# A change to a kernel

A Trainium2 kernel in Tile. Each change is traced through the code before it is run; then its result is given, and at the end why.

## The inputs

From the reference program:

~~~python
D_MODEL = 2048
BATCH = 1
SEQ = 256
DEPTH = 1
CHUNK = 64
PLE_DIM = 256
D_CONV = D_MODEL
CONV_WIDTH = 3
RET_HEADS = 8
RET_DK = D_MODEL // RET_HEADS
RET_DV = 2 * RET_DK
RET_QK = RET_HEADS * RET_DK
RET_V = RET_HEADS * RET_DV
D_FF = -(-8 * D_MODEL // (3 * 256)) * 256
ROPE_BASE = 10000.0
EPS = 1e-6
SPLITS = (D_CONV, D_CONV, D_CONV, RET_QK, RET_QK, RET_V, RET_V, D_MODEL, D_MODEL)
N_IN = sum(SPLITS)
kernel_name = "hybrid_shortconv_retention_block"
_first_inputs = setup_inputs
_narrow_inputs = setup_inputs
_drawn_inputs = setup_inputs
def setup_inputs(seed: int = 0) -> dict:
    key = jax.random.key(seed)
    ks = jax.random.split(key, 18)
    f32 = jnp.float32
    def w(k, shape, fan_in):
        return jax.random.normal(k, shape, f32) * (fan_in ** -0.5)
    def gain(k, shape):
        return 1.0 + 0.01 * jax.random.normal(k, shape, f32)
    return {
        "x": jax.random.normal(ks[0], (BATCH, SEQ, D_MODEL), f32),
        "p": jax.random.normal(ks[1], (DEPTH, BATCH, SEQ, PLE_DIM), f32),
        "g_mix": gain(ks[2], (DEPTH, D_MODEL)),
        "w_in": w(ks[3], (DEPTH, D_MODEL, N_IN), D_MODEL),
        "conv_w": w(ks[4], (DEPTH, CONV_WIDTH, D_CONV), CONV_WIDTH),
        "w_conv_out": w(ks[5], (DEPTH, D_CONV, D_MODEL), D_CONV),
        "g_ret": gain(ks[6], (DEPTH, RET_V)),
        "w_ret_out": w(ks[7], (DEPTH, RET_V, D_MODEL), RET_V),
        "w_o": w(ks[8], (DEPTH, D_MODEL, D_MODEL), D_MODEL),
        "g_ffn": gain(ks[9], (DEPTH, D_MODEL)),
        "w_ffn_in": w(ks[10], (DEPTH, D_MODEL, 2 * D_FF), D_MODEL),
        "w_ffn_out": w(ks[11], (DEPTH, D_FF, D_MODEL), D_FF),
        "g_ple": gain(ks[12], (DEPTH, D_MODEL)),
        "w_ple_gate": w(ks[13], (DEPTH, D_MODEL, D_MODEL), D_MODEL),
        "w_ple_proj": w(ks[14], (DEPTH, PLE_DIM, D_MODEL), PLE_DIM),
        "g_final": gain(ks[15], (D_MODEL,)),
    }
def setup_inputs(seed=0):
    import zlib
    import numpy as np
    out = dict(_first_inputs(seed))
    spreads = {}
    factors = {}
    for name, (base, spread) in spreads.items():
        noise = np.random.default_rng([zlib.crc32(name.encode()), seed]).standard_normal(out[name].shape)
        drawn = base * np.exp(spread * noise) if base else spread * noise
        out[name] = __import__('jax').numpy.asarray(drawn.astype(out[name].dtype))
    for name, factor in factors.items():
        out[name] = (out[name] * factor).astype(out[name].dtype)
    return out
def setup_inputs(seed=0):
    out = dict(_narrow_inputs(seed))
    wider = {'g_mix': 6.05, 'g_ret': 12.0, 'g_ffn': 10.32, 'g_ple': 12.0, 'g_final': 6.19}
    for name, times in wider.items():
        mean = out[name].mean()
        out[name] = (mean + times * (out[name] - mean)).astype(out[name].dtype)
    return out
def setup_inputs(seed=0):
    import zlib
    import numpy as np
    out = dict(_drawn_inputs(seed))
    spreads = {}
    factors = {'g_ple': 3.283}
    for name, (base, spread) in spreads.items():
        noise = np.random.default_rng([zlib.crc32(name.encode()), seed]).standard_normal(out[name].shape)
        drawn = base * np.exp(spread * noise) if base else spread * noise
        out[name] = __import__('jax').numpy.asarray(drawn.astype(out[name].dtype))
    for name, factor in factors.items():
        out[name] = (out[name] * factor).astype(out[name].dtype)
    return out
~~~

## The kernel

This version passes the check below. Parts that the changes do not touch are left out, as marked.

~~~python
from contextlib import ExitStack
from functools import partial
import numpy as np
import concourse.bass as bass
import concourse.tile as tile
from concourse import mybir
from concourse._compat import with_exitstack
from concourse.masks import make_identity
F32 = mybir.dt.float32
F32R = mybir.dt.float32r
AF = mybir.ActivationFunctionType
ALU = mybir.AluOpType
P = 128
D = 2048
S = 256
NT = S // P
PLE = 256
HEADS = 8
DK = 256
DV = 512
CHUNK = 64
D_FF = 5632
EPS = 1e-6
# ... lines 24 to 29 stand in the diff
C_RG = C_RV + HEADS * DV
C_GC = C_RG + HEADS * DV
C_GR = C_GC + D
G_MIX, G_FFN, G_PLE, G_CONV, G_RET = 0, 16, 32, 48, 96
def shape_constants():
    f32 = np.float32
    half = DK // 2
    inv = np.power(f32(ROPE_BASE), -np.arange(half, dtype=f32) / f32(half)).astype(f32)
    ang = np.arange(S, dtype=f32)[:, None] * inv[None, :]
    rope = np.stack([np.cos(ang), np.sin(ang)], axis=1).astype(f32)
    gamma = 1.0 - 2.0 ** (-5.0 - np.arange(HEADS))
    n, m = np.arange(S)[None, :], np.arange(S)[:, None]
# ... lines 42 to 46 left out
def block_kernel(
    ctx: ExitStack,
    tc: tile.TileContext,
    x: bass.AP,
    p: bass.AP,
    g_mix: bass.AP,
    w_in: bass.AP,
    conv_w: bass.AP,
    w_conv_out: bass.AP,
    g_ret: bass.AP,
    w_ret_out: bass.AP,
    w_o: bass.AP,
    g_ffn: bass.AP,
    w_ffn_in: bass.AP,
    w_ffn_out: bass.AP,
    g_ple: bass.AP,
    w_ple_gate: bass.AP,
    w_ple_proj: bass.AP,
    g_final: bass.AP,
    rope: bass.AP,
    masks: bass.AP,
    out: bass.AP,
):
# ... lines 70 to 87 stand in the diff
    def group_done():
        for item in waiting:
            item[0] -= 1
        while waiting and min(item[0] for item in waiting) <= 0:
            i = next(i for i, item in enumerate(waiting) if item[0] <= 0)
            waiting.pop(i)[1]()
    gains = const.tile([P, P], F32, name="gains")
    gains_in = small.tile([P, P], F32, name="gains_in", bufs=1)
    mix_in = small.tile([G_FFN, P], F32, name="mix_in", bufs=1)
# ... lines 97 to 101 left out
    warm = small.tile([P, NT], F32, name="warm", bufs=1)
    nc.scalar.activation(out=warm, in_=minus_half, func=AF.Sigmoid)
    warm_ps = aux("warm_ps")
    for i in range(16):
        nc.tensor.transpose(out=warm_ps[:, 0, :P], in_=ident, identity=ident)
    def transposed(src, j0, name):
        pt = aux(name)
        for t in range(NT):
            for j in range(2):
                nc.tensor.transpose(
                    out=pt[:, j, t * P : (t + 1) * P],
                    in_=src[:, t, (j0 + j) * P : (j0 + j + 1) * P],
# ... lines 114 to 120 stand in the diff
        for j0 in range(0, nk, 2):
            pt = transposed(src, j0, f"{name}_t{j0}")
            if gain is None:
                nc.scalar.copy(out=hi[:, j0 : j0 + 2, :], in_=pt)
                nc.vector.tensor_tensor(
                    out=lo[:, j0 : j0 + 2, :], in0=pt, in1=hi[:, j0 : j0 + 2, :].bitcast(F32), op=ALU.subtract
                )
            else:
                for j in range(2):
                    g = gains[:, gain + j0 + j : gain + j0 + j + 1]
                    nc.scalar.activation(out=hi[:, j0 + j, :], in_=pt[:, j, :], func=AF.Copy, scale=g)
                    nc.vector.scalar_tensor_tensor(
                        out=lo[:, j0 + j, :],
                        in0=pt[:, j, :],
                        scalar=g,
                        in1=hi[:, j0 + j, :].bitcast(F32),
# ... lines 137 to 143 stand in the diff
            at, jn = 0, min(step, kn - j)
            for w, c0, cn in pieces:
                nc.sync.dma_start(
                    out=raw[:, j : j + jn, at : at + cn],
                    in_=w[(k0 + j) * P : (k0 + j + jn) * P, c0 : c0 + cn].rearrange("(c p) n -> p c n", p=P),
# ... lines 149 to 160 stand in the diff
        return parts
    def products(ps, left, right, t, first, last):
        (xh, xl), (wh, wl) = left, right
        ts = slice(t * P, (t + 1) * P)
        nc.tensor.matmul(out=ps, lhsT=xh[:, ts], rhs=wh, start=first, stop=False)
# ... lines 166 to 172 stand in the diff
            kn = min(KG, nk - k0)
            raw = load(pieces, k0, kn, name) if loaded is None else loaded[k0 // KG]
            parts = split(raw, kn, name)
            for j in range(kn):
                for t in range(NT):
                    products(ps[t], lhs[k0 + j], parts[j], t, k0 + j == 0, k0 + j == nk - 1)
            group_done()
        return ps
    def rsqrt(r, var, scale, name, bias=EPS):
        n = r.shape[1]
        v, h, y, e = (
            small.tile([P, NT], F32, tag=f"{name}_{x}", name=f"{name}_{x}")[:, :n] for x in ("v", "h", "y", "e")
        )
        nc.vector.tensor_scalar(out=v, in0=var, scalar1=scale, scalar2=bias, op0=ALU.mult, op1=ALU.add)
        nc.gpsimd.tensor_tensor(out=y, in0=v, in1=minus_half[:, :n], op=ALU.pow)
        nc.vector.tensor_scalar(out=h, in0=v, scalar1=-0.5, scalar2=None, op0=ALU.mult)
        if n == 1:
            nc.vector.scalar_tensor_tensor(out=e, in0=y, scalar=h, in1=y, op0=ALU.mult, op1=ALU.mult)
# ... lines 191 to 194 left out
    class RowScale:
        def __init__(self, name, chunks=D // W):
            self.name = name
            self.parts = const.tile([P, NT, chunks], F32, name=f"{name}_parts")
            self.r = const.tile([P, NT], F32, name=f"{name}_r")
        def add(self, src, n, tiles=range(NT)):
            for t in tiles:
                junk = small.tile([P, W], F32, tag="junk", name="junk", bufs=1)
                nc.scalar.activation(
                    out=junk[:, : src.shape[2]],
                    in_=src[:, t, :],
                    func=AF.Square,
                    accum_out=self.parts[:, t, n : n + 1],
                )
        def done(self):
            s = small.tile([P, NT], F32, tag="ssum", name="ssum")
            nc.vector.reduce_sum(s, self.parts, axis=mybir.AxisListType.X)
            rsqrt(self.r, s, 1.0 / D, "rms")
            return [self.r[:, t : t + 1] for t in range(NT)]
        def so_far(self, t, n):
            s = small.tile([P, 1], F32, tag="part", name="part")
            nc.vector.reduce_sum(s, self.parts[:, t, :n], axis=mybir.AxisListType.X)
            nc.vector.tensor_scalar(out=s, in0=s, scalar1=1.0 / D, scalar2=EPS, op0=ALU.mult, op1=ALU.add)
            return s
# ... lines 219 to 225 stand in the diff
        t = blk([P, NT, W], F32, f"x_in{n}")
        step = W // 2 if n == 0 else W
# ... lines 228 to 241 stand in the diff
    r1 = rows1.done()
    for row, src in (
        (G_FFN, g_ffn),
        (G_PLE, g_ple),
        (G_CONV, conv_w.rearrange("a t d -> a (t d)")),
        (G_RET, g_ret),
    ):
        n = src.shape[1] // P
        nc.sync.dma_start(out=gains_in[row : row + n, :], in_=src[0].rearrange("(c p) -> c p", p=P))
    nc.vector.memset(gains_in[:G_FFN, :], 0.0)
    rope_sb = const.tile([P, NT, 2, DK // 2], F32, name="rope_sb")
    nc.sync.dma_start(out=rope_sb, in_=rope.rearrange("(t p) a f -> p t a f", p=P))
    def ready_gains():
        gains_ps = aux("gains_ps")
# ... lines 256 to 329 stand in the diff
        for i, m in enumerate((1, 0)):
            ms = slice(m * P, (m + 1) * P)
            for d in range(2):
                (qh, ql), (kh, kl) = qkT[d], qkT[2 + d]
                for n, (kk, qq) in enumerate(((kh, qh), (kh, ql), (kl, qh))):
                    nc.tensor.matmul(
                        out=sc[:, i, :], lhsT=kk[:, ms], rhs=qq, start=d == n == 0, stop=d == 1 and n == 2
                    )
        pr = small.tile([P, 3 * P], F32, tag="pr", name=f"pr{h}", bufs=1)
        ph = small.tile([P, 3 * P], F32R, tag="ph", name=f"ph{h}", bufs=1)
        pl = small.tile([P, 3 * P], F32R, tag="pl", name=f"pl{h}", bufs=1)
        nc.vector.tensor_tensor(
            out=pr, in0=sc.rearrange("p a n -> p (a n)")[:, P:], in1=mask, op=ALU.mult
        )
        nc.scalar.copy(out=ph, in_=pr)
        nc.vector.tensor_tensor(out=pl, in0=pr, in1=ph.bitcast(F32), op=ALU.subtract)
        return ph, pl
    def mix_values(h, ph, pl, vh, vl, on):
# ... lines 348 to 354 stand in the diff
                    nc.tensor.matmul(
                        out=o,
                        lhsT=pp[:, bs],
                        rhs=vv[:, m, :],
                        start=i == n == 0,
                        stop=i == len(blocks) - 1 and n == 2,
                    )
            bn = small.tile([P, 6], F32, tag="bn", name="bn")
            nc.vector.bn_stats(out=bn, in_=o)
            nc.vector.bn_aggr(out=stats[:, t, :], in_=bn)
            o_ps.append(o)
        rstd = small.tile([P, NT], F32, tag="rstd", name=f"rstd{h}")
        rsqrt(rstd, stats[:, :, 1], 1.0, "gn")
        for t in range(NT):
            nc.vector.tensor_scalar(
                out=on[:, t, :],
                in0=o_ps[t],
                scalar1=stats[:, t, 0:1],
                scalar2=rstd[:, t : t + 1],
                op0=ALU.subtract,
                op1=ALU.mult,
# ... lines 376 to 389 stand in the diff
            ab = blk([P, 2, 4, P], F32, f"ab{h}_{t}")
            for which in range(2):
                nc.vector.scalar_tensor_tensor(
                    out=ab[:, which],
                    in0=ps[t].rearrange("p (g f) -> p g f", f=P),
                    scalar=r1[t],
                    in1=rope_sb[:, t, which, :].unsqueeze(1).broadcast_to([P, 4, P]),
                    op0=ALU.mult,
                    op1=ALU.mult,
# ... lines 399 to 402 left out
            nc.vector.tensor_tensor(
                out=o4[:, :, 0, :], in0=a4[:, :, 0, :], in1=b4[:, :, 1, :], op=ALU.subtract
            )
            nc.vector.tensor_tensor(out=o4[:, :, 1, :], in0=a4[:, :, 1, :], in1=b4[:, :, 0, :], op=ALU.add)
        qkT = []
        later(2, partial(turn_qk, h, qk, qkT))
        ps = project(hT, D // P, [(w_in[0], C_RV + h * DV, DV)], f"v{h}")
        vh = blk([P, NT, W], F32R, f"vh{h}")
        vl = blk([P, NT, W], F32R, f"vl{h}")
        for t in range(NT):
            nc.scalar.activation(out=vh[:, t, :], in_=ps[t], func=AF.Copy, scale=r1[t])
            nc.vector.scalar_tensor_tensor(
                out=vl[:, t, :],
                in0=ps[t],
                scalar=r1[t],
                in1=vh[:, t, :].bitcast(F32),
                op0=ALU.mult,
# ... lines 420 to 493 stand in the diff
        nc.scalar.activation(out=y[:, t, :], in_=pg, func=AF.Sigmoid, scale=r3[t])
        nc.vector.tensor_tensor(out=y[:, t, :], in0=pp, in1=y[:, t, :], op=ALU.mult)
        nc.vector.tensor_tensor(out=y[:, t, :], in0=y[:, t, :], in1=part[:, t, :], op=ALU.add)
        rows4.add(y, n, [t])
    last = D // W - 1
    for n in range(last):
        pg = project(h3T, D // P, [(w_ple_gate[0], n * W, W)], f"pg{n}")
        if n == 0:
            r3 = rows3.done()
        gf = blk([P, W], F32, f"gf{n}")
        nc.sync.dma_start(out=gf, in_=g_final[n * W : (n + 1) * W].partition_broadcast(P))
        pp = project(pT, PLE // P, [(w_ple_proj[0], n * W, W)], f"pp{n}")
        y = blk([P, NT, W], F32, f"x3_{n}")
        x3.append(y)
        for t in range(NT):
            embed(t, n, pg[t], pp[t], y, x2[n])
            nc.vector.tensor_tensor(out=y[:, t, :], in0=y[:, t, :], in1=gf, op=ALU.mult)
    gf = blk([P, W], F32, f"gf{last}")
    nc.sync.dma_start(out=gf, in_=g_final[last * W :].partition_broadcast(P))
    pp = project(pT, PLE // P, [(w_ple_proj[0], last * W, W)], f"pp{last}")
    parts = []
    for k0 in range(0, D // P, KG):
        raw = load([(w_ple_gate[0], last * W, W)], k0, KG, f"pg{last}_{k0}")
        parts += split(raw, KG, f"pg{last}_{k0}", pool=blk_pool)
    y = blk([P, NT, W], F32, f"x3_{last}")
# ... lines 519 to 525 stand in the diff
            embed(t, last + i, pg, pp[t][:, half], y[:, :, half], x2[last][:, :, half])
            if i == 0:
                s = rows4.so_far(t, last + 1)
        r4 = rows4.done_with(t, last + 1, s)
        ends = [(z, None) for z in x3] + [(y, gf)]
        for n, (z, g) in enumerate(ends):
            z = z[:, t, :]
            if g is not None:
                nc.vector.scalar_tensor_tensor(out=z, in0=z, scalar=r4, in1=g, op0=ALU.mult, op1=ALU.mult)
            elif n == 0:
                nc.vector.tensor_scalar(out=z, in0=z, scalar1=r4, scalar2=None, op0=ALU.mult)
            else:
                nc.scalar.activation(out=z, in_=z, func=AF.Copy, scale=r4)
            nc.sync.dma_start(out=out_v[:, t, n * W : (n + 1) * W], in_=z)
_INS = [
    "x", "p", "g_mix", "w_in", "conv_w", "w_conv_out", "g_ret", "w_ret_out", "w_o",
    "g_ffn", "w_ffn_in", "w_ffn_out", "g_ple", "w_ple_gate", "w_ple_proj", "g_final",
]
def kernel(**inputs):
# ... lines 545 to 550 left out
    for name, value in given:
        a = np.ascontiguousarray(value)
        arrays[f"in_{name}_dram"] = a
        args.append(
            nc.dram_tensor(f"in_{name}_dram", a.shape, mybir.dt.from_np(a.dtype), kind="ExternalInput").ap()
        )
    args.append(nc.dram_tensor("out_0_dram", (1, S, D), F32, kind="ExternalOutput").ap())
# ... lines 558 to 561 left out
~~~

## The check

Each version is built for the chip and then run in the instruction-level simulator with its race detector on. The run must end, and the outputs must be finite and agree with the reference within bounds. A version can fail by a data race, a semaphore race, a deadlock, NaN or inf, wrong values, a read of memory that it has not written, or a refusal by the build. The simulator fills memory that was never written with NaN and refuses most reads of bytes that still belong to an earlier tile. Tile gives a tile its slot at its first write; tiles of one tag take their slots in the order in which the code first writes them, while other ready work may be reordered; a deadlock over slots is found when the kernel is built.

## Change 1, to the kernel above

~~~diff
--- before.py
+++ after.py
@@ -24,6 +24,9 @@
 ROPE_BASE = 10000.0
 W = 512
 KG = 4
+NBLK = 30
+FAST3 = (False, True, False, True, False, True, False, False)
+FAST4 = (False, True, False, True, True, False, True, False)
 C_B, C_C, C_V = 0, D, 2 * D
 C_Q, C_K = 3 * D, 4 * D
 C_RV = 5 * D
@@ -70,18 +73,21 @@
     nc = tc.nc
     PSUM = bass.MemoryType.PSUM
     const = ctx.enter_context(tc.tile_pool(name="const", bufs=1))
-    blk_pool = ctx.enter_context(tc.tile_pool(name="blk", bufs=36))
-    raw_pool = ctx.enter_context(tc.tile_pool(name="raw", bufs=4))
-    split_pool = ctx.enter_context(tc.tile_pool(name="split", bufs=3))
     small = ctx.enter_context(tc.tile_pool(name="small", bufs=2))
-    ps_mm = ctx.enter_context(tc.tile_pool(name="ps_mm", bufs=4, space=PSUM))
-    ps_aux = ctx.enter_context(tc.tile_pool(name="ps_aux", bufs=4, space=PSUM))
+    blk_pool = ctx.enter_context(tc.tile_pool(name="blk", bufs=NBLK))
+    diff_pool = ctx.enter_context(tc.tile_pool(name="diff", bufs=4))
+    raw_pool = ctx.enter_context(tc.tile_pool(name="raw", bufs=3))
+    part_pool = ctx.enter_context(tc.tile_pool(name="part", bufs=6))
+    ps_pool = ctx.enter_context(tc.tile_pool(name="ps", bufs=8, space=PSUM))
+    dram_pool = ctx.enter_context(tc.tile_pool(name="dram", bufs=1, space=bass.MemoryType.DRAM))
     x_v = x[0].rearrange("(t p) n -> p t n", p=P)
     out_v = out[0].rearrange("(t p) n -> p t n", p=P)
     def blk(shape, dtype, name):
         return blk_pool.tile(shape, dtype, tag="blk", name=name)
     def aux(name):
-        return ps_aux.tile([P, 2, S], F32, tag="aux", name=name)
+        return ps_pool.tile([P, 2, S], F32, tag="ps", name=name)
+    def bank(name):
+        return ps_pool.tile([P, W], F32, tag="ps", name=name)
     waiting = []
     def later(groups, fn):
         waiting.append([groups, fn])
@@ -114,7 +120,7 @@
                     identity=ident,
                 )
         return pt
-    def transposed_split(src, name, gain=None, wide=W):
+    def transposed_split(src, name, gain=None, wide=W, forms=None, tiles=None):
         nk = wide // P
         hi = blk([P, nk, S], F32R, f"{name}_hi")
         lo = blk([P, nk, S], F32R, f"{name}_lo")
@@ -137,7 +143,108 @@
                         op0=ALU.mult,
                         op1=ALU.subtract,
                     )
-        return [(hi[:, j, :], lo[:, j, :]) for j in range(nk)]
+        turned = [(hi[:, j, :], lo[:, j, :]) for j in range(nk)]
+        if tiles is not None:
+            tiles.append((hi, lo))
+        if forms is not None:
+            further_forms(hi, lo, *forms, name)
+        return turned
+    t1, t2 = slice(0, P), slice(P, 2 * P)
+    def further_forms(hi, lo, forms, fast, name):
+        stt = nc.vector.scalar_tensor_tensor
+        tt = nc.vector.tensor_tensor
+        for j0 in range(0, hi.shape[1], 2):
+            i = len(forms)
+            if not any(fast[i:]):
+                forms.append(None)
+                continue
+            js = slice(j0, j0 + 2)
+            a = small.tile([P, 2, S], F32, tag="form_a", name=f"{name}_a", bufs=1)
+            tt(out=a, in0=hi[:, js, :].bitcast(F32), in1=lo[:, js, :].bitcast(F32), op=ALU.add)
+            n = 4 if fast[i] else 2
+            mix = small.tile([P, 4, P], F32, tag="form_m", name=f"{name}_m", bufs=1)[:, :n, :]
+            if fast[i]:
+                a11, a12, a21, a22 = a[:, 0, t1], a[:, 1, t1], a[:, 0, t2], a[:, 1, t2]
+                stt(out=mix[:, 0, :], in0=a21, scalar=-1.0, in1=a22, op0=ALU.mult, op1=ALU.subtract)
+                stt(out=mix[:, 1, :], in0=mix[:, 0, :], scalar=-1.0, in1=a11, op0=ALU.mult, op1=ALU.subtract)
+                tt(out=mix[:, 2, :], in0=a11, in1=a21, op=ALU.subtract)
+                tt(out=mix[:, 3, :], in0=a12, in1=mix[:, 1, :], op=ALU.subtract)
+                more = blk([P, 2, 4, P], F32R, f"{name}_s")
+            else:
+                tt(out=mix, in0=a[:, :, t1], in1=a[:, :, t2], op=ALU.subtract)
+                more = diff_pool.tile([P, 2, 2, P], F32R, tag="diff", name=f"{name}_d")
+            nc.scalar.copy(out=more[:, 0], in_=mix)
+            tt(out=more[:, 1], in0=mix, in1=more[:, 0].bitcast(F32), op=ALU.subtract)
+            forms.append([(more[:, 0, k, :], more[:, 1, k, :]) for k in range(n)])
+    def thrice(ps, stat, mov, first, last):
+        (xh, xl), (wh, wl) = stat, mov
+        nc.tensor.matmul(out=ps, lhsT=xh, rhs=wh, start=first, stop=False)
+        nc.tensor.matmul(out=ps, lhsT=xh, rhs=wl, start=False, stop=False)
+        nc.tensor.matmul(out=ps, lhsT=xl, rhs=wh, start=False, stop=last)
+    def product_group(lhs, forms, fast, w, c1, c2, name):
+        last_fast = max(i for i, f in enumerate(fast) if f)
+        left = {p: 0 for p in range(1, 9)}
+        for i, f in enumerate(fast):
+            for p in (1, 2, 3, 4, 5, 6, 7) if f else (2, 4, 3, 5) if i < last_fast else (2, 4, 3, 8):
+                left[p] += 1 if f else 2
+        total, banks = dict(left), {}
+        def add(p, stat, mov):
+            if p not in banks:
+                banks[p] = bank(f"{name}_p{p}")
+            thrice(banks[p], stat, mov, left[p] == total[p], left[p] == 1)
+            left[p] -= 1
+        tt = nc.vector.tensor_tensor
+        ca = blk([P, NT, W], F32, f"{name}_ca")
+        cb = blk([P, NT, W], F32, f"{name}_cb")
+        for i, f in enumerate(fast):
+            rows = w[2 * i * P : 2 * (i + 1) * P, :].rearrange("(c p) n -> p c n", p=P)
+            raw = raw_pool.tile([P, 4, W], F32, tag="raw", name=f"{name}_raw{i}")
+            nc.sync.dma_start(out=raw[:, 1:3, :], in_=rows[:, :, c1 : c1 + W])
+            nc.sync.dma_start(out=raw[:, 0:4:3, :], in_=rows[:, :, c2 : c2 + W])
+            blocks = lhs[2 * i : 2 * i + 2]
+            (a11, a21), (a12, a22) = ([(h[:, t], l[:, t]) for t in (t1, t2)] for h, l in blocks)
+            if f:
+                b11, b21, b22 = halves(raw[:, 1:4, :], f"{name}_b{i}")
+                tt(out=raw[:, 1, :], in0=raw[:, 1, :], in1=raw[:, 0, :], op=ALU.subtract)
+                tt(out=raw[:, 0, :], in0=raw[:, 3, :], in1=raw[:, 0, :], op=ALU.subtract)
+                tt(out=raw[:, 3, :], in0=raw[:, 3, :], in1=raw[:, 1, :], op=ALU.add)
+                tt(out=raw[:, 2, :], in0=raw[:, 2, :], in1=raw[:, 3, :], op=ALU.subtract)
+                t3, tt1, t4, tt2 = halves(raw, f"{name}_t{i}")
+                s1, s2, s3, s4 = forms[i]
+                for p, stat, mov in (
+                    (1, a11, b11),
+                    (2, a12, b21),
+                    (3, s4, b22),
+                    (7, s3, t3),
+                    (6, s2, tt2),
+                    (5, s1, tt1),
+                    (4, a22, t4),
+                ):
+                    add(p, stat, mov)
+            else:
+                b12, b11, b21, b22 = halves(raw, f"{name}_b{i}")
+                for j, (x1, x2, b1, b2) in enumerate(((a11, a21, b11, b12), (a12, a22, b21, b22))):
+                    add(2, x1, b1)
+                    add(4, x2, b1)
+                    if i < last_fast:
+                        add(5, x2, b2)
+                        add(3, forms[i][j], b2)
+                    else:
+                        add(3, x1, b2)
+                        add(8, x2, b2)
+            if i == last_fast:
+                nc.scalar.copy(out=ca[:, 0, :], in_=banks[1])
+                tt(out=cb[:, 0, :], in0=banks[6], in1=ca[:, 0, :], op=ALU.add)
+                tt(out=ca[:, 1, :], in0=banks[7], in1=cb[:, 0, :], op=ALU.add)
+                tt(out=cb[:, 1, :], in0=banks[5], in1=ca[:, 1, :], op=ALU.add)
+                tt(out=cb[:, 0, :], in0=banks[5], in1=cb[:, 0, :], op=ALU.add)
+            if i < len(fast) - 1:
+                group_done()
+        for p, c, t in ((2, ca, 0), (4, ca, 1), (3, cb, 0), (8, cb, 1)):
+            if p in banks:
+                tt(out=c[:, t, :], in0=banks[p], in1=c[:, t, :], op=ALU.add)
+        group_done()
+        return ca, cb
     def load(pieces, k0, kn, name, step=KG):
         raw = raw_pool.tile([P, KG, W], F32, tag="raw", name=f"{name}_raw")
         for j in range(0, kn, step):
@@ -149,12 +256,25 @@
                 )
                 at += cn
         return raw
+    def load_pair(w, k, c1, c2, name):
+        raw = raw_pool.tile([P, 4, W], F32, tag="raw", name=f"{name}_raw")
+        rows = w[k * P : (k + 2) * P, :].rearrange("(c p) n -> p c n", p=P)
+        nc.sync.dma_start(out=raw[:, 0:2, :], in_=rows[:, :, c1 : c1 + W])
+        nc.sync.dma_start(out=raw[:, 2:4, :], in_=rows[:, :, c2 : c2 + W])
+        return raw
     last_copy = [None]
-    def split(raw, kn, name, pool=split_pool):
+    def halves(src, name):
+        n = src.shape[1]
+        hi, lo = (part_pool.tile([P, 4, W], F32R, tag="part", name=f"{name}_{x}") for x in ("hi", "lo"))
+        last_copy[0] = nc.scalar.copy(out=hi[:, :n, :], in_=src)
+        nc.vector.tensor_tensor(out=lo[:, :n, :], in0=src, in1=hi[:, :n, :].bitcast(F32), op=ALU.subtract)
+        return [(hi[:, j, :], lo[:, j, :]) for j in range(n)]
+    def split(raw, kn, name, pool=None):
+        if pool is None:
+            return halves(raw[:, :kn, :], name)
         parts = []
         for h0 in range(0, kn, 2):
-            tags = ("hi", "lo") if pool is split_pool else ("blk", "blk")
-            hi, lo = (pool.tile([P, 2, W], F32R, tag=g, name=f"{name}_{x}{h0}") for g, x in zip(tags, ("hi", "lo")))
+            hi, lo = (pool.tile([P, 2, W], F32R, tag="blk", name=f"{name}_{x}{h0}") for x in ("hi", "lo"))
             last_copy[0] = nc.scalar.copy(out=hi, in_=raw[:, h0 : h0 + 2, :])
             nc.vector.tensor_tensor(out=lo, in0=raw[:, h0 : h0 + 2, :], in1=hi.bitcast(F32), op=ALU.subtract)
             parts += [(hi[:, j, :], lo[:, j, :]) for j in range(2)]
@@ -166,7 +286,7 @@
         nc.tensor.matmul(out=ps, lhsT=xh[:, ts], rhs=wl, start=False, stop=False)
         nc.tensor.matmul(out=ps, lhsT=xl[:, ts], rhs=wh, start=False, stop=last)
     def project(lhs, nk, pieces, name, loaded=None, before=None):
-        ps = [ps_mm.tile([P, W], F32, tag="mm", name=f"{name}_ps{t}") for t in range(NT)]
+        ps = [bank(f"{name}_ps{t}") for t in range(NT)]
         for k0 in range(0, nk, KG):
             if before is not None:
                 before(k0)
@@ -219,7 +339,7 @@
         def done_with(self, t, n, s):
             rsqrt(self.r[:, t : t + 1], self.parts[:, t, n : n + 1], 1.0 / D, "rms", bias=s)
             return self.r[:, t : t + 1]
-    hT = []
+    hT, hT_tiles = [], []
     rows1 = RowScale("r1")
     x_in, loaded = [], []
     for n in range(D // W):
@@ -228,14 +348,14 @@
         for c in range(n * W, (n + 1) * W, step):
             nc.sync.dma_start(out=t[:, :, c - n * W : c - n * W + step], in_=x_v[:, :, c : c + step])
         x_in.append(t)
-        loaded.append(load([(w_in[0], C_C, W)], n * KG, KG, "cc0", step=2))
+        loaded.append(load([(w_in[0], C_RG, W)], n * KG, KG, "g0", step=2))
     mix_ps = aux("mix_ps")
     nc.tensor.transpose(out=mix_ps[:, 0, :G_FFN], in_=mix_in, identity=ident[:G_FFN, :G_FFN])
     nc.vector.tensor_copy(gains[:, :G_FFN], mix_ps[:, 0, :G_FFN])
     def ready_x(k0):
         n = k0 // KG
-        hT.extend(transposed_split(x_in[n], f"hT{n}", G_MIX + 4 * n))
-    first = project(hT, D // P, [], "cc0", loaded=loaded, before=ready_x)
+        hT.extend(transposed_split(x_in[n], f"hT{n}", G_MIX + 4 * n, tiles=hT_tiles))
+    first = project(hT, D // P, [], "g0", loaded=loaded, before=ready_x)
     with tc.issue_after(last_copy[0].ins):
         for n in range(D // W):
             rows1.add(x_in[n], n)
@@ -256,74 +376,6 @@
         nc.tensor.transpose(out=gains_ps[:, 0, :P], in_=gains_in, identity=ident)
         nc.vector.tensor_copy(gains[:, G_FFN:], gains_ps[:, 0, G_FFN:P])
     later(3, ready_gains)
-    ycT = []
-    def conv_u(n, u, uT, y):
-        nc.vector.memset(uT[:, :, 0:2], 0.0)
-        for j0 in (0, 2):
-            pt = transposed(u, j0, f"uT{n}_{j0}")
-            nc.scalar.copy(out=uT[:, j0 : j0 + 2, 2:], in_=pt)
-        for j in range(4):
-            c = G_CONV + 4 * n + j
-            nc.vector.tensor_scalar(
-                out=y[:, j, :], in0=uT[:, j, 0:S], scalar1=gains[:, c : c + 1], scalar2=None, op0=ALU.mult
-            )
-            for tap in (1, 2):
-                c += 16
-                nc.vector.scalar_tensor_tensor(
-                    out=y[:, j, :],
-                    in0=uT[:, j, tap : tap + S],
-                    scalar=gains[:, c : c + 1],
-                    in1=y[:, j, :],
-                    op0=ALU.mult,
-                    op1=ALU.add,
-                )
-    def conv_gate(n, cb, y):
-        yh = blk([P, 4, S], F32R, f"ych{n}")
-        yl = blk([P, 4, S], F32R, f"ycl{n}")
-        for j0 in (0, 2):
-            js = slice(j0, j0 + 2)
-            pt = transposed(cb, j0, f"bT{n}_{j0}")
-            nc.vector.tensor_tensor(out=y[:, js, :], in0=pt, in1=y[:, js, :], op=ALU.mult)
-            nc.scalar.copy(out=yh[:, js, :], in_=y[:, js, :])
-            nc.vector.tensor_tensor(
-                out=yl[:, js, :], in0=y[:, js, :], in1=yh[:, js, :].bitcast(F32), op=ALU.subtract
-            )
-        ycT.extend((yh[:, j, :], yl[:, j, :]) for j in range(4))
-    for n in range(D // W):
-        ps = first if n == 0 else project(hT, D // P, [(w_in[0], C_C + n * W, W)], f"cc{n}")
-        cc = blk([P, NT, W], F32, f"cc{n}")
-        for t in range(NT):
-            nc.scalar.activation(out=cc[:, t, :], in_=ps[t], func=AF.Copy, scale=r1[t])
-        ps = project(hT, D // P, [(w_in[0], C_V + n * W, W)], f"cv{n}")
-        u = blk([P, NT, W], F32, f"u{n}")
-        for t in range(NT):
-            nc.vector.scalar_tensor_tensor(
-                out=u[:, t, :], in0=ps[t], scalar=r1[t], in1=cc[:, t, :], op0=ALU.mult, op1=ALU.mult
-            )
-        uT = small.tile([P, 4, S + 2], F32, tag="uT", name=f"uT{n}", bufs=1)
-        y = blk([P, 4, S], F32, f"y{n}")
-        later(1, partial(conv_u, n, u, uT, y))
-        ps = project(hT, D // P, [(w_in[0], C_B + n * W, W)], f"cb{n}")
-        cb = blk([P, NT, W], F32, f"cb{n}")
-        for t in range(NT):
-            nc.scalar.activation(out=cb[:, t, :], in_=ps[t], func=AF.Copy, scale=r1[t])
-        later(1, partial(conv_gate, n, cb, y))
-    conv_part, gate_ret = [], []
-    for n in range(D // W):
-        ps = project(hT, D // P, [(w_in[0], C_GC + n * W, W)], f"gc{n}")
-        gc = blk([P, NT, W], F32, f"gc{n}")
-        for t in range(NT):
-            nc.scalar.activation(out=gc[:, t, :], in_=ps[t], func=AF.Sigmoid, scale=r1[t])
-        ps = project(hT, D // P, [(w_in[0], C_GR + n * W, W)], f"gr{n}")
-        gr = blk([P, NT, W], F32, f"gr{n}")
-        for t in range(NT):
-            nc.scalar.activation(out=gr[:, t, :], in_=ps[t], func=AF.Sigmoid, scale=r1[t])
-        gate_ret.append(gr)
-        ps = project(ycT, D // P, [(w_conv_out[0], n * W, W)], f"co{n}")
-        co = blk([P, NT, W], F32, f"co{n}")
-        for t in range(NT):
-            nc.vector.tensor_tensor(out=co[:, t, :], in0=ps[t], in1=gc[:, t, :], op=ALU.mult)
-        conv_part.append(co)
     yrT = []
     def scores(h, qkT, mask):
         sc = aux(f"sc{h}")
@@ -348,7 +400,7 @@
         o_ps = []
         stats = small.tile([P, NT, 2], F32, tag="stats", name=f"stats{h}")
         for t, blocks in enumerate((((1, 0),), ((2, 0), (0, 1)))):
-            o = ps_aux.tile([P, W], F32, tag="aux", name=f"o{h}_{t}")
+            o = bank(f"o{h}_{t}")
             for i, (b, m) in enumerate(blocks):
                 bs = slice(b * P, (b + 1) * P)
                 for n, (pp, vv) in enumerate(((ph, vh), (ph, vl), (pl, vh))):
@@ -376,14 +428,32 @@
             )
     def turn_qk(h, qk, qkT):
         qkT.extend(transposed_split(qk, f"qkT{h}"))
-    def attend(h, qkT, mask, vh, vl, on):
+    def attend(h, qkT, mask, vh, vl, on, sg):
         ph, pl = scores(h, qkT, mask)
-        later(1, partial(mix_values, h, ph, pl, vh, vl, on))
+        later(1, partial(mix, h, ph, pl, vh, vl, on, sg))
+    def mix(h, ph, pl, vh, vl, on, sg):
+        mix_values(h, ph, pl, vh, vl, on)
+        if sg is not None:
+            gated(h, on, sg)
+    def gated(h, on, sg):
+        nc.vector.tensor_tensor(out=on, in0=on, in1=sg, op=ALU.mult)
+        later(1, partial(turn_y, h, on))
     def turn_y(h, on):
         yrT.extend(transposed_split(on, f"yrT{h}", G_RET + 4 * h))
-    for h in range(HEADS):
+    def gate(h, ps=None):
+        if ps is None:
+            ps = project(hT, D // P, [(w_in[0], C_RG + h * DV, DV)], f"g{h}")
+        sg = blk([P, NT, W], F32, f"sg{h}")
+        for t in range(NT):
+            nc.scalar.activation(out=sg[:, t, :], in_=ps[t], func=AF.Sigmoid, scale=r1[t])
+            nc.vector.scalar_tensor_tensor(
+                out=sg[:, t, :], in0=ps[t], scalar=r1[t], in1=sg[:, t, :], op0=ALU.mult, op1=ALU.mult
+            )
+        return sg
+    def head(h, ps=None, gate_last=False):
         mask = small.tile([P, 3 * P], F32, tag="mask", name=f"mask{h}")
         nc.sync.dma_start(out=mask, in_=masks[h])
+        sg = None if gate_last else gate(h, ps)
         ps = project(hT, D // P, [(w_in[0], C_Q + h * DK, DK), (w_in[0], C_K + h * DK, DK)], f"qk{h}")
         qk = blk([P, NT, W], F32, f"qk{h}")
         for t in range(NT):
@@ -420,74 +490,187 @@
                 op1=ALU.subtract,
             )
         on = blk([P, NT, W], F32, f"on{h}")
-        later(1, partial(attend, h, qkT, mask, vh, vl, on))
-        ps = project(hT, D // P, [(w_in[0], C_RG + h * DV, DV)], f"g{h}")
-        sg = blk([P, NT, W], F32, f"sg{h}")
-        for t in range(NT):
-            nc.scalar.activation(out=sg[:, t, :], in_=ps[t], func=AF.Sigmoid, scale=r1[t])
+        later(1, partial(attend, h, qkT, mask, vh, vl, on, sg))
+        if gate_last:
+            gated(h, on, gate(h))
+    acc = [dram_pool.tile([P, NT, W], F32, name=f"acc{n}") for n in range(D // W)]
+    def ret_out(half):
+        for n in range(0, D // W, 2):
+            cs = (n, n + 1)
+            ps = {(c, t): bank(f"ro{half}_{c}_ps{t}") for c in cs for t in range(NT)}
+            for i in range(D // P // 2):
+                k = half * D // P + 2 * i
+                raw = load_pair(w_ret_out[0], k, n * W, (n + 1) * W, f"ro{half}_{n}")
+                ws = halves(raw, f"ro{half}_{n}_{i}")
+                for j in range(2):
+                    for c in cs:
+                        for t in range(NT):
+                            ts = slice(t * P, (t + 1) * P)
+                            xh, xl = yrT[k + j]
+                            thrice(
+                                ps[c, t], (xh[:, ts], xl[:, ts]), ws[2 * (c - n) + j], i == j == 0, i == 7 and j == 1
+                            )
+                group_done()
+            for c in cs:
+                part = blk([P, NT, W], F32, f"acc{half}_{c}")
+                if half == 1:
+                    nc.sync.dma_start(out=part, in_=acc[c])
+                for t in range(NT):
+                    if half == 0:
+                        nc.scalar.copy(out=part[:, t, :], in_=ps[c, t])
+                    else:
+                        nc.vector.tensor_tensor(out=part[:, t, :], in0=ps[c, t], in1=part[:, t, :], op=ALU.add)
+                nc.sync.dma_start(out=acc[c], in_=part)
+    head(0, first)
+    for h in range(1, HEADS // 2):
+        head(h)
+    head(4)
+    ret_out(0)
+    for h in range(5, HEADS):
+        head(h, gate_last=h == HEADS - 1)
+    ycT, ycF, ycT_tiles = [], [], []
+    def conv_u(n, u, uT, y):
+        nc.vector.memset(uT[:, :, 0:2], 0.0)
+        for j0 in (0, 2):
+            pt = transposed(u, j0, f"uT{n}_{j0}")
+            nc.scalar.copy(out=uT[:, j0 : j0 + 2, 2:], in_=pt)
+        for j in range(4):
+            c = G_CONV + 4 * n + j
+            nc.scalar.activation(out=y[:, j, :], in_=uT[:, j, 0:S], func=AF.Copy, scale=gains[:, c : c + 1])
+            for tap in (1, 2):
+                c += 16
+                nc.vector.scalar_tensor_tensor(
+                    out=y[:, j, :],
+                    in0=uT[:, j, tap : tap + S],
+                    scalar=gains[:, c : c + 1],
+                    in1=y[:, j, :],
+                    op0=ALU.mult,
+                    op1=ALU.add,
+                )
+    def conv_gate(n, cb, y):
+        yh = blk([P, 4, S], F32R, f"ych{n}")
+        yl = blk([P, 4, S], F32R, f"ycl{n}")
+        for j0 in (0, 2):
+            js = slice(j0, j0 + 2)
+            pt = transposed(cb, j0, f"bT{n}_{j0}")
+            nc.vector.tensor_tensor(out=y[:, js, :], in0=pt, in1=y[:, js, :], op=ALU.mult)
+            nc.scalar.copy(out=yh[:, js, :], in_=y[:, js, :])
+            nc.vector.tensor_tensor(
+                out=yl[:, js, :], in0=y[:, js, :], in1=yh[:, js, :].bitcast(F32), op=ALU.subtract
+            )
+        ycT.extend((yh[:, j, :], yl[:, j, :]) for j in range(4))
+        ycT_tiles.append((yh, yl))
+    hF = []
+    for n in range(D // W):
+        further_forms(*hT_tiles[n], hF, FAST3, f"hF{n}")
+    ys = {}
+    def conv_cv(n):
+        c, v = product_group(hT, hF, FAST3, w_in[0], C_C + n * W, C_V + n * W, f"cv{n}")
+        for t in range(NT):
+            nc.scalar.activation(out=c[:, t, :], in_=c[:, t, :], func=AF.Copy, scale=r1[t])
             nc.vector.scalar_tensor_tensor(
-                out=sg[:, t, :], in0=ps[t], scalar=r1[t], in1=sg[:, t, :], op0=ALU.mult, op1=ALU.mult
+                out=v[:, t, :], in0=v[:, t, :], scalar=r1[t], in1=c[:, t, :], op0=ALU.mult, op1=ALU.mult
             )
-            nc.vector.tensor_tensor(out=on[:, t, :], in0=on[:, t, :], in1=sg[:, t, :], op=ALU.mult)
-        later(1, partial(turn_y, h, on))
-    mT = []
+        uT = small.tile([P, 4, S + 2], F32, tag="uT", name=f"uT{n}", bufs=1)
+        ys[n] = blk([P, 4, S], F32, f"y{n}")
+        later(2, partial(conv_u, n, v, uT, ys[n]))
+    def conv_b(n):
+        bs = product_group(hT, hF, FAST3, w_in[0], C_B + n * W, C_B + (n + 1) * W, f"cb{n}")
+        for i, b in enumerate(bs):
+            for t in range(NT):
+                nc.scalar.activation(out=b[:, t, :], in_=b[:, t, :], func=AF.Copy, scale=r1[t])
+            later(2 + i, partial(conv_gate, n + i, b, ys[n + i]))
+    conv_cv(0)
+    ret_out(1)
+    conv_cv(1)
+    conv_b(0)
+    conv_cv(2)
+    conv_cv(3)
+    conv_b(2)
+    gates, mT = [], []
     def turn_m(n, m):
-        mT.extend(transposed_split(m, f"mT{n}"))
+        mT.extend(transposed_split(m, f"mT{n}", forms=(mF, FAST3)))
     for n in range(D // W):
-        ps = project(yrT, HEADS * DV // P, [(w_ret_out[0], n * W, W)], f"ro{n}")
-        m = blk([P, NT, W], F32, f"m{n}")
-        for t in range(NT):
-            nc.vector.tensor_tensor(out=m[:, t, :], in0=ps[t], in1=gate_ret[n][:, t, :], op=ALU.mult)
-            nc.vector.tensor_tensor(out=m[:, t, :], in0=m[:, t, :], in1=conv_part[n][:, t, :], op=ALU.add)
-        later(1, partial(turn_m, n, m))
-    x1, h2T = [], []
+        if n == 3:
+            later(4, partial(further_forms, *ycT_tiles[0], ycF, FAST3, "ycF0"))
+        gc, gr = product_group(hT, hF, FAST3, w_in[0], C_GC + n * W, C_GR + n * W, f"gate{n}")
+        for g in (gc, gr):
+            for t in range(NT):
+                nc.scalar.activation(out=g[:, t, :], in_=g[:, t, :], func=AF.Sigmoid, scale=r1[t])
+        ret = blk([P, NT, W], F32, f"ret{n}")
+        nc.sync.dma_start(out=ret, in_=acc[n])
+        nc.vector.tensor_tensor(out=gr, in0=gr, in1=ret, op=ALU.mult)
+        gates.append((gc, gr))
+    mF = []
+    for n in range(1, D // W):
+        further_forms(*ycT_tiles[n], ycF, FAST3, f"ycF{n}")
+    for n in range(0, D // W, 2):
+        ms = product_group(ycT, ycF, FAST3, w_conv_out[0], n * W, (n + 1) * W, f"co{n}")
+        for i, m in enumerate(ms):
+            gc, gr = gates[n + i]
+            nc.vector.tensor_tensor(out=m, in0=m, in1=gc, op=ALU.mult)
+            nc.vector.tensor_tensor(out=m, in0=m, in1=gr, op=ALU.add)
+            later(2 + i, partial(turn_m, n + i, m))
+    x1, h2T, h2F = [], [], []
     rows2 = RowScale("r2")
-    def turn_x(n, xn, rows, gain, turned, name):
-        turned.extend(transposed_split(xn, f"{name}{n}", gain + 4 * n))
+    def turn_x(n, xn, rows, gain, turned, name, forms=None):
+        turned.extend(transposed_split(xn, f"{name}{n}", gain + 4 * n, forms=forms))
         rows.add(xn, n)
-    for n in range(D // W):
-        res = blk([P, NT, W], F32, f"res{n}")
-        nc.sync.dma_start(out=res, in_=x_v[:, :, n * W : (n + 1) * W])
-        ps = project(mT, D // P, [(w_o[0], n * W, W)], f"wo{n}")
-        xn = blk([P, NT, W], F32, f"x1_{n}")
-        for t in range(NT):
-            nc.vector.tensor_tensor(out=xn[:, t, :], in0=ps[t], in1=res[:, t, :], op=ALU.add)
-        x1.append(xn)
-        later(1, partial(turn_x, n, xn, rows2, G_FFN, h2T, "h2T"))
-    aT = []
+    for n in range(0, D // W, 2):
+        xs = product_group(mT, mF, FAST3, w_o[0], n * W, (n + 1) * W, f"wo{n}")
+        for i, xn in enumerate(xs):
+            res = blk([P, NT, W], F32, f"res{n + i}")
+            nc.sync.dma_start(out=res, in_=x_v[:, :, (n + i) * W : (n + i + 1) * W])
+            nc.vector.tensor_tensor(out=xn, in0=xn, in1=res, op=ALU.add)
+            x1.append(xn)
+            later(2 + i, partial(turn_x, n + i, xn, rows2, G_FFN, h2T, "h2T", (h2F, FAST4)))
+    aT = {}
+    x2, h3T, pT = x1, [], []
+    rows3 = RowScale("r3")
+    NF = D_FF // W
+    scale2 = [None]
     def turn_a(n, a):
-        aT.extend(transposed_split(a, f"aT{n}"))
-    for n in range(D_FF // W):
-        ps = project(h2T, D // P, [(w_ffn_in[0], n * W, W)], f"fa{n}")
-        if n == 0:
-            r2 = rows2.done()
+        aT[n] = transposed_split(a, f"aT{n}")
+    def ffn_in(n):
+        a, b = product_group(h2T, h2F, FAST4, w_ffn_in[0], n * W, D_FF + n * W, f"f{n}")
+        r2 = scale2[0] = scale2[0] or rows2.done()
         sa = blk([P, NT, W], F32, f"sa{n}")
         for t in range(NT):
-            nc.scalar.activation(out=sa[:, t, :], in_=ps[t], func=AF.Sigmoid, scale=r2[t])
+            nc.scalar.activation(out=sa[:, t, :], in_=a[:, t, :], func=AF.Sigmoid, scale=r2[t])
             nc.vector.scalar_tensor_tensor(
-                out=sa[:, t, :], in0=ps[t], scalar=r2[t], in1=sa[:, t, :], op0=ALU.mult, op1=ALU.mult
+                out=a[:, t, :], in0=a[:, t, :], scalar=r2[t], in1=sa[:, t, :], op0=ALU.mult, op1=ALU.mult
             )
-        ps = project(h2T, D // P, [(w_ffn_in[0], D_FF + n * W, W)], f"fb{n}")
-        for t in range(NT):
             nc.vector.scalar_tensor_tensor(
-                out=sa[:, t, :], in0=ps[t], scalar=r2[t], in1=sa[:, t, :], op0=ALU.mult, op1=ALU.mult
+                out=a[:, t, :], in0=b[:, t, :], scalar=r2[t], in1=a[:, t, :], op0=ALU.mult, op1=ALU.mult
             )
-        later(1, partial(turn_a, n, sa))
-    x2, h3T, pT = [], [], []
-    rows3 = RowScale("r3")
+        later(2, partial(turn_a, n, a))
+    def ffn_out(chunks, c, last=False):
+        ps = [bank(f"fo{chunks[0]}_{c}_ps{t}") for t in range(NT)]
+        for n in chunks:
+            raw = load([(w_ffn_out[0], c * W, W)], n * KG, KG, f"fo{n}_{c}")
+            ws = split(raw, KG, f"fo{n}_{c}")
+            for j in range(KG):
+                for t in range(NT):
+                    ends = n == chunks[0] and j == 0, n == chunks[-1] and j == KG - 1
+                    products(ps[t], aT[n][j], ws[j], t, *ends)
+            group_done()
+        for t in range(NT):
+            nc.vector.tensor_tensor(out=x1[c][:, t, :], in0=ps[t], in1=x1[c][:, t, :], op=ALU.add)
+        if last:
+            later(1, partial(turn_x, c, x2[c], rows3, G_PLE, h3T, "h3T"))
     def turn_p(p_in):
         pT.extend(transposed_split(p_in, "pT", wide=PLE))
-    for n in range(D // W):
-        if n == 1:
-            p_in = blk([P, NT, PLE], F32, "p_in")
-            nc.sync.dma_start(out=p_in, in_=p[0, 0].rearrange("(t p) n -> p t n", p=P))
-            later(4, partial(turn_p, p_in))
-        ps = project(aT, D_FF // P, [(w_ffn_out[0], n * W, W)], f"fo{n}")
-        xn = blk([P, NT, W], F32, f"x2_{n}")
-        for t in range(NT):
-            nc.vector.tensor_tensor(out=xn[:, t, :], in0=ps[t], in1=x1[n][:, t, :], op=ALU.add)
-        x2.append(xn)
-        later(1, partial(turn_x, n, xn, rows3, G_PLE, h3T, "h3T"))
+    for n in range(NF):
+        ffn_in(n)
+        if n >= 2:
+            part = (n // 2 - 1) * 2
+            for c in (0, 1) if n % 2 == 0 and n < NF - 1 else (2, 3) if n % 2 else ():
+                ffn_out((part, part + 1), c)
+    p_in = blk([P, NT, PLE], F32, "p_in")
+    nc.sync.dma_start(out=p_in, in_=p[0, 0].rearrange("(t p) n -> p t n", p=P))
+    later(4, partial(turn_p, p_in))
+    for c in range(D // W):
+        ffn_out((NF - 3, NF - 2, NF - 1), c, last=True)
     x3 = []
     rows4 = RowScale("r4", D // W + 1)
     def embed(t, n, pg, pp, y, part):
@@ -519,7 +702,7 @@
     halves = [slice(0, W // 2), slice(W // 2, W)]
     for t in range(NT):
         for i, half in enumerate(halves):
-            pg = ps_mm.tile([P, W], F32, tag="mm", name=f"pg{last}_{t}{i}")[:, half]
+            pg = bank(f"pg{last}_{t}{i}")[:, half]
             for k in range(D // P):
                 wh, wl = parts[k]
                 products(pg, h3T[k], (wh[:, half], wl[:, half]), t, k == 0, k == D // P - 1)
~~~

### Trace

1. Hunks in order.
- Constants NBLK=30, FAST3, FAST4.
- Pools: blk 36 to 30, new diff (4), raw 4 to 3, part (6) replaces split, one PSUM tag "ps" with 8 slots, DRAM pool; `bank`.
- `transposed_split` gains `forms`, `tiles`; new `further_forms`, `thrice`, `product_group`.
- `load_pair`, function `halves`, `split` default.
- `project`, `mix_values` and the tail take `bank`.
- The first projection reads C_RG.
- Conv moves behind the heads; `head`, `gate`, `ret_out`, DRAM `acc`.
- Gates, conv_out, w_o, FFN rewritten; `x2 = x1`.

2. Name `halves`. The tail rebinds `halves = [slice...]`. The last `project` and `split` calls are printed above that line, and the rebinding comes after them. Closed.

3. Opening with raw bufs=3. Four `loaded` tiles are live in program order. Load 3 waits on the release of load 0, whose readers are the copy and subtract in `halves` at k0=0. Can those wait on something behind load 3? `x_in3` is issued before load 3. The DMA of `mix_in` lies in left-out lines 97 to 101, ahead of the loop. A slot is taken at first write, so the stall resolves.

4. Algebra. s1=-(a21+a22), s2=a21+a22-a11, s3=a11-a21, s4=a12-s2. Raw holds [b12,b11,b21,b22]. After the four subtractions: raw1=b11-b12, raw0=b22-b12, raw3=b22+b11-b12, raw2=b21-raw3. The unpacking gives t3=raw0, tt1=raw1, t4=raw2, tt2=raw3. With Winograd T1=b12-b11: p5=S1·T1 (two signs cancel), p6=S2·T2, p7=S3·T3, p4=-a22·(T2-b21). C11=p1+p2, C21=p1+p6+p7+p4, C22=p1+p6+p7+p5 (plus p8, from the slow pairs behind last_fast), C12=p1+p6+p5+p3, as the evacuation lines form them. Slow pair before last_fast: p5 gets x2·b2, which enters C12 and C22; p3 gets (x1-x2)·b2, so C12 receives x1·b2. Exact.

5. Start and stop counts, FAST3 (last_fast=5). left[2]=3+10=13, with adds 2 per slow pair and 1 per fast pair: 13. left[5]=3+6=9, left[3]=13, left[8]=4 (i=6,7), left[1]=left[6]=left[7]=3. FAST4 (last_fast=6): left[5]=4+6=10, left[8]=2. Each product owns a bank, so the rule in the Trainium skill, "PSUM — Partial Sum Buffer", that a start clears the bits of its whole bank harms no other group.

6. Forms indices. `i=len(forms)` runs 0..7, one per pair. FAST3 gives None at 6, 7; FAST4 at 7; neither is read, since `i < last_fast` fails there. `more[:, 0]` is [P,4,P] or [P,2,P], matching `mix`. The PSUM-reading `tt` lines take one PSUM input each; stt inputs all start at partition 0.

7. Deferred timing, 8 `group_done` per group.
- mT: co2's `later(2)`, `later(3)` fire after i=1 and i=2 of wo0. Pair 4 is needed at i=4. h2T is the same. `mF` is bound before the first `turn_m` fires.
- `rows2.done()` runs after f0, when all four `add` calls are traced.
- ycT: conv_b(2)'s gates fire in gate0; ycF0 fires in gate3, ahead of ycF1..3.
- Heads: attend queued after v(h) fires at group 1 of the next projection, mix at 2, turn_y at 3. qkT fires at group 2 of v. For h=7, mix fires at group 2 of gate(7), before `gated`. turn_y(3) fires inside head 4, before `ret_out(0)`; turn_y(4) fires in ret_out(0); turn_y(7) in conv_cv(0), before `ret_out(1)`. Order is kept.
- `uT` (bufs=1): conv_u(n) fires two groups into the next call, before uT(n+1) is written.
- FFN: chunks (0,1) at n=2,3, (2,3) at 4,5, (4,5) at 6,7, (6,7) at 8,9, none at n=10, then (8,9,10). turn_a(10) fires after chunk 9 of c=0, one group before `aT[10]` is read. h3T chunk 3 fires at group 1 of pg0, needed at k0=12.

8. PSUM slots. At i=0 banks 2,4,5,3 open; at i=1 banks 1,7,6 join: 7 live, one free. Deferred `aux` tiles use that slot, and each is released by its own copy and subtract. Bank 8 opens after 1,5,6,7 are evacuated. In ret_out(0): 4 banks, plus two `o` tiles, plus aux. The tail: 2 pp plus pg. All within 8.

9. diff slots (4). hF takes 3 (i=0,2,4) and is read until gate3 i=4. ycF0 i=0 takes the fourth; the other ycF diffs follow gate3. mF: turn_m(0) fires at co2 i=1 with three ycF diffs live, giving 4. turn_m(1) fires after co2 i=2; ycF i=0 and i=2 are dead by then. h2F under FAST4 (i=0,2,5) follows that pattern against mF. No cycle.

10. blk slots (30), where six were lost. Persistent: hT 8, hF 3.
- Head 4: hT 8 + yrT 8 = 16, plus sg, qk, 2 ab, qkT 2, vh, vl, on and leftovers of head 3, about 27.
- End of conv_cv(0): 11 + yrT4..7 8 + ca, cb = 21.
- conv_b(2): 11 + ycT0,1 4 + y2, y3, v3, ca, cb: about 21.
- gate3: 11 + ycT 8 + gates 6 + ca, cb 2 = 27; ycF0 adds one `_s`: 28, and hT chunk 0 is dead by i=3. `ret3` comes after hT is freed. ca and cb take slots only at i=5.
- co2: ycT 8 + 3, gates 4 remaining, m0, m1, mT 4 + 2 forms, ca, cb: at most 25.
- FFN n=10: x1 4 + h2T 8 + h2F 4 = 16; aT8, aT9 4; a9, ca, cb, sa: 24. At n=9: aT6,7,8 6, a8, ca, cb, sa: 26.
- Tail: x2 1..4, h3T 8, x3 4, parts 16 (4 splits × 4 tiles). 8+16+4+x2[3]+gf = 30, with pT (2) dead after pp3 and x2[0..2] dead after their embeds. Is it exactly full? h3T 8, parts 16, x3_0..2 3, x2[3] 1, gf3 1 = 29, and x3_3 at its first write makes 30. It fits with none to spare; gf0..2 are released by their multiplies.

11. SBUF. A blk slot is 4 KiB: 120. diff 4×2=8, raw 3×8=24, part 6×8=48: 200 KiB = 204800 B. small as printed: gains_in 512, mix_in 512, junk 2048, pr/ph/pl 4608, mask 3072, uT 4128, form_a 2048, form_m 2048 = 18976. const: gains 512, ident 512, rope 2048 = 3072. Sum 226848 B, plus small statistic tiles. The Trainium skill, "SBUF — State Buffer", gives 224 KiB active (229376 B) and about 208 KiB with the scratch reserved. The passing version: blk 144, raw 32, split 2×3×4=24, also 200 KiB, plus 17952 B = 222752 B, already above 208 KiB. So the working limit is higher than 208 KiB; against 229376 B some 2.5 KiB remain for about 25 tiny tiles. The exact padding and limit are not printed.

12. DRAM `acc`: written in ret_out(0), read and rewritten in ret_out(1), read into `ret`. They are pool tiles, so Tile places the waits that the Trainium skill, "DMA: Bandwidth & Descriptors", requires between dependent DMAs. The shared tag question: default tags from distinct names `acc{n}`.

13. Weighing. No certain fault was found. The thinnest margins are the SBUF total (step 11), then the full blk pool in the tail (step 10). The riskiest new access is the in-place rewrite of `raw`, closed by `halves(raw[:, 1:4, :], ...)` being traced before it on the tracked tile. A pass is expected.

Verdict before the run: it passes the check (chance of passing: 62 in 100).

### Result

The version passed the check. It also gave the right result on a Trainium2 chip.

## Why change 1 passed

A near version deadlocked:

~~~text
DeadlockException: Deadlock detected!
Tile uT1_5776 (needed by I-5854, InstMemset from kernel.py::522) is waiting for a slot of tag 'uT' of pool 'small' (bufs=1); all of that tag's slots are held by uT0_4951.
Tile o7_1_4697 (needed by I-4698, InstMatmult from kernel.py::406) is waiting for a slot of tag 'ps' of pool 'ps' (bufs=8); all of that tag's slots are held by cv0_p1_4665, cv0_p2_4602, cv0_p3_4614, cv0_p4_4606, cv0_p5_4610, cv0_p6_4679, cv0_p7_4675, o7_0_4690.
[cut]
~~~

From that version to this one (the hunks that bear on the fault; 5 others are left out):

~~~diff
--- before.py
+++ after.py
@@ -428,17 +429,17 @@
     def turn_qk(h, qk, qkT):
         qkT.extend(transposed_split(qk, f"qkT{h}"))
-    def attend(h, qkT, mask, vh, vl, sg):
+    def attend(h, qkT, mask, vh, vl, on, sg):
         ph, pl = scores(h, qkT, mask)
-        on = blk([P, NT, W], F32, f"on{h}")
-        later(1, partial(mix_and_gate, h, ph, pl, vh, vl, on, sg))
-    def mix_and_gate(h, ph, pl, vh, vl, on, sg):
+        later(1, partial(mix, h, ph, pl, vh, vl, on, sg))
+    def mix(h, ph, pl, vh, vl, on, sg):
         mix_values(h, ph, pl, vh, vl, on)
+        if sg is not None:
+            gated(h, on, sg)
+    def gated(h, on, sg):
         nc.vector.tensor_tensor(out=on, in0=on, in1=sg, op=ALU.mult)
         later(1, partial(turn_y, h, on))
     def turn_y(h, on):
         yrT.extend(transposed_split(on, f"yrT{h}", G_RET + 4 * h))
-    def head(h, ps=None):
-        mask = small.tile([P, 3 * P], F32, tag="mask", name=f"mask{h}")
-        nc.sync.dma_start(out=mask, in_=masks[h])
+    def gate(h, ps=None):
         if ps is None:
             ps = project(hT, D // P, [(w_in[0], C_RG + h * DV, DV)], f"g{h}")
@@ -449,4 +450,9 @@
                 out=sg[:, t, :], in0=ps[t], scalar=r1[t], in1=sg[:, t, :], op0=ALU.mult, op1=ALU.mult
             )
+        return sg
+    def head(h, ps=None, gate_last=False):
+        mask = small.tile([P, 3 * P], F32, tag="mask", name=f"mask{h}")
+        nc.sync.dma_start(out=mask, in_=masks[h])
+        sg = None if gate_last else gate(h, ps)
         ps = project(hT, D // P, [(w_in[0], C_Q + h * DK, DK), (w_in[0], C_K + h * DK, DK)], f"qk{h}")
         qk = blk([P, NT, W], F32, f"qk{h}")
@@ -484,6 +490,9 @@
                 op1=ALU.subtract,
             )
-        later(1, partial(attend, h, qkT, mask, vh, vl, sg))
-    acc = []
+        on = blk([P, NT, W], F32, f"on{h}")
+        later(1, partial(attend, h, qkT, mask, vh, vl, on, sg))
+        if gate_last:
+            gated(h, on, gate(h))
+    acc = [dram_pool.tile([P, NT, W], F32, name=f"acc{n}") for n in range(D // W)]
     def ret_out(half):
         for n in range(0, D // W, 2):
@@ -517,6 +528,6 @@
     ret_out(0)
     for h in range(5, HEADS):
-        head(h)
-    ycT, ycF = [], []
+        head(h, gate_last=h == HEADS - 1)
+    ycT, ycF, ycT_tiles = [], [], []
     def conv_u(n, u, uT, y):
         nc.vector.memset(uT[:, :, 0:2], 0.0)
~~~

The tight place is the 8-slot tag `ps`. From pair i=1, `product_group` holds seven banks (p1 to p7). `mix_values` needs two together: `o7_0` is last read by the `tensor_scalar` into `on`, which needs `rstd`. `rsqrt(rstd, stats[:, :, 1], ...)` reads the statistics of both tiles.

In the near version `head(h)` ended with the v projection. `attend` therefore fired at the first `group_done` of `cv0`, and `mix_and_gate` at the second. The message shows the result: seven `cv0` banks plus `o7_0_4690` fill the tag, and `o7_1_4697` needs a ninth slot.

The message is cut. The likely closing edge is Tile's rule that tiles of one tag are first written in code order. Freeing bank 1 needs the copy into `ca`, a `blk` tile written after `on7`, and `on7` needs `o7_1`. The `uT1_5776` wait is likely downstream.

The deciding rule comes from the code and the message: seven banks plus two tiles needed at once exceed `bufs=8`, and freeing those banks likely waits for `o7_1` itself.

The same `mix_values` lines stand in the passing kernel. They are protected by `head(h, gate_last=h == HEADS - 1)` with `gated(h, on, gate(h))`. `attend` and `mix` fire inside `gate(7)`, whose projection holds two banks. Only `turn_y` falls into `cv0`, and each of its `aux` tiles is freed without another `ps` slot. `gate_last` alone on the near version: not run.

The trace in hindsight. The forecast was right, but the closest risk was never tested. Step 7 placed head 7's mix in `gate(7)` and step 8 counted seven banks; no step joined them, and step 13 ranked other risks.

Step 8, "each is released by its own copy and subtract": the tiles of `conv_u` are freed by a copy alone, those of `conv_gate` by a multiply. Step 9, "three ycF diffs live, giving 4": pair 0's diff is last read at i=0, so two live, giving 3. Step 4, "the four subtractions": the lines are three subtractions and one addition (`raw[:, 3, :]` uses `ALU.add`); the values that the step derives are right. Step 10 counts a9 live at n=10 and a8 at n=9, but `turn_a(9)` and `turn_a(8)` have already fired in the `ffn_out` calls before those groups, so its sums are 23 and 25.

Step 3 rested on left-out lines, step 12's tags on a guess. The build settles both margins: 30 `blk` slots suffice, and 226848 B fits, above the roughly 208 KiB that the Trainium skill, "SBUF — State Buffer", calls usable.

To carry over. When a change lets one routine hold nearly all slots of a PSUM tag and work is deferred by a group count, find where each deferred call fires. Count the slots it needs at the same time against those left free at that point.
